# A change to a kernel

A Trainium2 kernel in Tile. Each change is traced through the code before it is run; then its result is given, and at the end why.

## The inputs

From the reference program:

~~~python
D_MODEL = 1024
BATCH = 1
SEQ = 2048
DEPTH = 1
DEC_BATCH = 8
DEC_SEQ = 1
PAST_LEN = 16384
PAGE_SIZE = 128
EPS = 1e-6
D_LRU = D_MODEL
LRU_BLOCKS = 8
LRU_BW = D_LRU // LRU_BLOCKS
LRU_C = 8.0
CONV_W = 4
GLA_HEADS = 4
GLA_DV = D_MODEL // GLA_HEADS
GLA_DK = GLA_DV // 2
GLA_RANK = 16
GLA_TAU = 16.0
GLA_CHUNK = 64
D_GLA = GLA_HEADS * GLA_DV
D_MIX = D_LRU + D_GLA
IN_SIZES = (D_LRU, D_LRU, GLA_HEADS * GLA_DK, GLA_HEADS * GLA_DK, D_GLA, GLA_RANK, D_GLA)
D_IN = sum(IN_SIZES)
SPLITS = [int(s) for s in np.cumsum(IN_SIZES)[:-1]]
kernel_name = "hymba_rglru_gla_adaln_step"
_drawn_inputs = setup_inputs
def setup_inputs(seed: int = 0) -> dict:
    key = jax.random.key(seed)
    ks = jax.random.split(key, 24)
    nrm = lambda k, s, sc: jax.random.normal(k, s, jnp.float32) * sc
    u = jax.random.uniform(ks[14], (DEPTH, D_LRU), jnp.float32, 0.9, 0.999)
    s = u ** (1.0 / LRU_C)
    lru_lambda = jnp.log(s) - jnp.log1p(-s)
    return {
        "x_prompt": nrm(ks[0], (BATCH, SEQ, D_MODEL), 1.0),
        "x_sample": nrm(ks[1], (DEC_BATCH, DEC_SEQ, D_MODEL), 1.0),
        "state_lru_h": nrm(ks[2], (DEPTH, DEC_BATCH, D_LRU), 0.5),
        "state_lru_conv": nrm(ks[3], (DEPTH, DEC_BATCH, CONV_W - 1, D_LRU), 1.0),
        "state_gla": nrm(ks[4], (DEPTH, DEC_BATCH, GLA_HEADS, GLA_DK, GLA_DV), 1.0),
        "c_prompt": nrm(ks[5], (BATCH, D_MODEL), 1.0),
        "c_sample": nrm(ks[6], (DEC_BATCH, D_MODEL), 1.0),
        "g_norm": 1.0 + nrm(ks[7], (DEPTH, D_MODEL), 0.02),
        "w_ada": nrm(ks[8], (DEPTH, D_MODEL, 3 * D_MODEL), 0.5 * D_MODEL ** -0.5),
        "b_ada": nrm(ks[9], (DEPTH, 3 * D_MODEL), 0.02),
        "w_in": nrm(ks[10], (DEPTH, D_MODEL, D_IN), D_MODEL ** -0.5),
        "conv_w": nrm(ks[11], (DEPTH, CONV_W, D_LRU), CONV_W ** -0.5),
        "conv_b": nrm(ks[12], (DEPTH, D_LRU), 0.02),
        "w_gate_x": nrm(ks[13], (DEPTH, LRU_BLOCKS, LRU_BW, LRU_BW), LRU_BW ** -0.5),
        "b_gate_x": nrm(ks[15], (DEPTH, D_LRU), 0.02),
        "w_gate_a": nrm(ks[16], (DEPTH, LRU_BLOCKS, LRU_BW, LRU_BW), LRU_BW ** -0.5),
        "b_gate_a": nrm(ks[17], (DEPTH, D_LRU), 0.02),
        "lru_lambda": lru_lambda,
        "w_gla_g2": nrm(ks[18], (DEPTH, GLA_RANK, GLA_HEADS * GLA_DK), GLA_RANK ** -0.5),
        "b_gla_g2": nrm(ks[19], (DEPTH, GLA_HEADS * GLA_DK), 0.02),
        "g_gla_norm": 1.0 + nrm(ks[20], (DEPTH, GLA_HEADS, GLA_DV), 0.02),
        "w_out": nrm(ks[21], (DEPTH, D_MIX, D_MODEL), D_MIX ** -0.5),
        "g_final": 1.0 + nrm(ks[22], (D_MODEL,), 0.02),
    }
def setup_inputs(seed=0):
    import zlib
    import numpy as np
    out = dict(_drawn_inputs(seed))
    spreads = {}
    factors = {'b_gate_x': 8.0, 'b_gate_a': 8.0, 'b_gla_g2': 5.926, 'g_gla_norm': 8.0, 'g_final': 2.796}
    for name, (base, spread) in spreads.items():
        noise = np.random.default_rng([zlib.crc32(name.encode()), seed]).standard_normal(out[name].shape)
        drawn = base * np.exp(spread * noise) if base else spread * noise
        out[name] = __import__('jax').numpy.asarray(drawn.astype(out[name].dtype))
    for name, factor in factors.items():
        out[name] = (out[name] * factor).astype(out[name].dtype)
    return out
~~~

## The kernel

This version passes the check below. Parts that the changes do not touch are left out, as marked.

~~~python
import heapq
from contextlib import ExitStack, contextmanager
import concourse.bass as bass
import concourse.tile as tile
from concourse import mybir
from concourse._compat import with_exitstack
F32 = mybir.dt.float32
F32R = mybir.dt.float32r
I32 = mybir.dt.int32
AF = mybir.ActivationFunctionType
OP = mybir.AluOpType
P = 128
D = 1024
KT = D // P
T = 2048
TH = T // 2
NS = 8
H = 4
DK = 128
DV = 256
RANK = 16
EPS = 1e-6
# ... lines 23 to 25 left out
NROW = 46
KM = 16
PAD, PAD_XP, PAD_WO = 16, 32, 32
SEGS = (((0, 512), (512, 512)), ((0, 384), (384, 384), (768, 264)))
HEADS = (3, 0, 1, 2)
LRU_TILES = ((0,), (1, 2), (3, 4), (5, 6, 7))
def dram(ap, off, pattern):
    return bass.AP(tensor=ap.tensor, offset=ap.offset + off, ap=pattern)
@with_exitstack
def hybrid_kernel(ctx, tc, i, o):
    nc = tc.nc
    V, S, G, PE, SP = nc.vector, nc.scalar, nc.gpsimd, nc.tensor, nc.sync
    const = ctx.enter_context(tc.tile_pool(name="const", bufs=1))
    dpool = ctx.enter_context(tc.tile_pool(name="dpool", bufs=1, space=bass.MemoryType.DRAM))
    psum = ctx.enter_context(tc.tile_pool(name="psum", bufs=1, space=bass.MemoryType.PSUM))
    def acc():
        return psum.tile([P, 512], F32, tag="acc", name="acc", bufs=4)
    def tps():
        return psum.tile([P, 512], F32, tag="tp", name="tp", bufs=2)
    mixd = dpool.tile([16, P, 16, P], F32, tag="mixd", name="mixd")
    gated = dpool.tile([P, 256], F32, tag="gated", name="gated")
    vsd = dpool.tile([H, NS, DV], F32, tag="vsd", name="vsd")
    ident = const.tile([P, P], F32, name="ident")
    p1 = ExitStack()
    cp = p1.enter_context(tc.tile_pool(name="cp", bufs=1))
    hnp = p1.enter_context(tc.tile_pool(name="hnp", bufs=1))
    wp = p1.enter_context(tc.tile_pool(name="wp", bufs=2))
    xp = p1.enter_context(tc.tile_pool(name="xp", bufs=2))
    xp.tile([P, PAD_XP], F32, name="pad", bufs=1)
    jp = xp.tile([P, 512], I32, tag="f512", name="jp")[:, :P]
    G.iota(jp, pattern=[[1, P]], base=0, channel_multiplier=-1)
    V.tensor_scalar(ident, jp, 0.0, None, op0=OP.is_equal)
    stT = const.tile([P, KT, 20], F32, name="stT")
    mixs = const.tile([P, 16, NS], F32, name="mixs")
    sel4 = const.tile([P, NS], F32, name="sel4")
    sel2 = const.tile([P, 2, NS], F32, name="sel2")
# ... lines 62 to 64 left out
    mask = cp.tile([P, 1, P], F32, name="mask")
    V.tensor_scalar(mask[:, 0], jp, 0.0, None, op0=OP.is_ge)
    jc = cp.tile([P, 1], I32, name="jc")
    V.tensor_copy(jc, jp[:, 0:1])
    am = cp.tile([P, 4, P], F32, name="am")
    V.memset(am, 0.0)
    amh = cp.tile([P, 4, P], F32R, name="amh")
    aml = cp.tile([P, 4, P], F32R, name="aml")
    vecT = cp.tile([P, KT, NROW], F32, name="vecT")
    sc = cp.tile([P, KT, 32], F32, tag="sc", name="sc")
    V.memset(sc, 0.0)
    Gm = cp.tile([P, KT, 9], F32, name="Gm")
    Sh = cp.tile([P, KT, 9], F32, name="Sh")
    gsc = cp.tile([P, KT], F32, name="gsc")
    hbx = cp.tile([P, KT], F32, name="hbx")
    hba = cp.tile([P, KT], F32, name="hba")
    lc2 = cp.tile([P, KT], F32, name="lc2")
    lc4 = cp.tile([P, KT], F32, name="lc4")
    St = [cp.tile([P, DV], F32, name=f"S{h}") for h in range(H)]
    xac = cp.tile([P, KT, 3], F32, name="xac")
    hc = cp.tile([P, KT], F32, name="hc")
    g2s = cp.tile([P, H * DK], F32R, name="g2s")
# ... lines 87 to 89 left out
    def in_order():
        traced = nc.cur_bb.bb.instructions
        before = {id(x) for x in traced}
        yield
        for x in list(traced):
            if id(x) in before or x.engine == SP.engine:
                continue
            if x.engine in last:
                tc.add_manual_dep(x, last[x.engine].name, mybir.DependencyInfo(
                    mybir.DependencyClass.NoSync, mybir.DependencyReason.DATA), reason="in_order")
            last[x.engine] = x
    def rsqrt(pool, out, ss, n, rows, scale):
        y = pool.tile([P, 16], F32, tag="rs_y", name="rs_y", bufs=1)[:rows, :n]
        t = pool.tile([P, 16], F32, tag="rs_t", name="rs_t", bufs=1)[:rows, :n]
        x = pool.tile([P, 16], F32, tag="rs_x", name="rs_x", bufs=1)[:rows, :n]
        V.tensor_scalar(x, ss, scale, EPS, op0=OP.mult, op1=OP.add)
        V.tensor_scalar(t.bitcast(I32), x.bitcast(I32), 1, None, op0=OP.logical_shift_right)
        V.tensor_scalar(y.bitcast(I32), t.bitcast(I32), -1, 0x5F3759DF, op0=OP.mult, op1=OP.add)
        for it in range(3):
            V.tensor_tensor(t, y, y, op=OP.mult)
            V.scalar_tensor_tensor(t, t, -0.5, x, op0=OP.mult, op1=OP.mult)
            V.scalar_tensor_tensor(out if it == 2 else y, t, 1.5, y, op0=OP.add, op1=OP.mult)
    gls = hnp.tile([P, TH + NS], F32R, name="gls")
    for c in (0, 512, TH + NS - 512):
        S.copy(gls[:, c:c + 512], am)
    hnp.tile([P, PAD], F32, name="pad")
    hh = hnp.tile([P, KT, TH + 64], F32R, name="hh")
    hl = hnp.tile([P, KT, TH + 64], F32R, name="hl")
    def square_sum(pool, out, x, m, n, tag="f512"):
        junk = pool.tile([P, 1024], mybir.dt.bfloat16, tag=tag, name="junk", bufs=2)
        S.activation(junk[:m, :n], x, AF.Square, accum_out=out)
    def squares(pool, xt, m=P, tag="f512", ss=None, j0=0):
        if ss is None:
            ss = pool.tile([P, 4], F32, tag="ss", name="ss", bufs=2)
        for j, x in enumerate(xt, j0):
            square_sum(pool, ss[:m, j:j + 1], x[:m], m, D, tag)
        return ss
    def scales(pool, ss, n, m=P):
        rs = pool.tile([P, 4], F32, tag="rs", name="rs", bufs=2)
        rsqrt(pool, rs[:m, :n], ss[:m, :n], n, m, 1.0 / D)
        return rs
    def times(xt, rs, m=P, j0=0):
        for j, x in enumerate(xt, j0):
            V.tensor_scalar(x[:m], x[:m], rs[:m, j:j + 1], None, op0=OP.mult)
    def normalize(pool, xt, m=P, tag="f512"):
        times(xt, scales(pool, squares(pool, xt, m, tag), len(xt), m), m)
    def modulate(xt, g, kts):
        c = slice(g * 256, (g + 1) * 256)
        for k2 in range(kts[0], kts[1], 2):
            pt = tps().rearrange("p (k t) -> p k t", k=2)
            f = xp.tile([P, 2, 256], F32, tag="f512", name="hnf")
# ... lines 141 to 148 left out
    def turn(xt, k):
        pt = tps()
        for m, kt in enumerate(k):
            for j, x in enumerate(xt):
                PE.transpose(pt[:, (m * len(xt) + j) * P:(m * len(xt) + j + 1) * P], x[:, kt * P:(kt + 1) * P], ident)
        return pt
    def apply(pt, t0, k, m):
        c = slice(t0 * P, (t0 + m) * P)
        f = xp.tile([P, 512], F32, tag="f512", name="hnf")
        w = m * P
        for j, kt in enumerate(k):
            S.activation(f[:, j * w:(j + 1) * w], pt[:, j * w:(j + 1) * w], AF.Identity,
                         scale=Gm[:, kt, 8:9], bias=Sh[:, kt, 8:9])
        h, l = [y[:, k[0]:k[-1] + 1, c] for y in (hh, hl)]
        f = f.rearrange("p (k t) -> p k t", t=w)
        G.tensor_scalar(h, f, 1.0, 0.0, op0=OP.mult, op1=OP.add)
        V.tensor_tensor(l, f, h.bitcast(F32), op=OP.subtract)
    def hn_load(g):
        xt = []
        for j in range(2):
            q = 2 * g + j
            if q in (0, 1, 7):
                x = xp.tile([P, TH + NS], F32, tag="xt", name="xt")[:, :D]
            elif q == 2:
                x = gp.tile([P, D], F32, tag="on", name="xo")
            else:
                x = gp.tile([P, D], F32, tag="vh" if q < 5 else "vl", name="xv", bufs=2)
            t0 = TH + q * P
            SP.dma_start(x, i["x_prompt"][0, t0:t0 + P])
            xt.append(x)
        normalize(xp, xt)
        return xt
    fs = cp.tile([P, KT, NS], F32, name="fs")
    def modulate_samples(pool, xn):
        pt = tps()[:, :64].rearrange("p (k b) -> p k b", b=NS)
        for kt in range(KT):
            PE.transpose(pt[:, kt], xn[:NS, kt * P:(kt + 1) * P], ident[:NS, :NS])
        V.tensor_tensor(fs, pt, Gm[:, :, :NS], op=OP.mult)
        V.tensor_tensor(fs, fs, Sh[:, :, :NS], op=OP.add)
    def hn_sample():
        c = slice(TH, TH + NS)
        V.tensor_copy(hh[:, :, c], fs)
        V.tensor_tensor(hl[:, :, c], fs, hh[:, :, c].bitcast(F32), op=OP.subtract)
    parts = {}
    stores, splits = [], []
    def weights(col, n, k0=0, nk=KT, samples=False, both=None, later=False):
        q = 48 if n == DV else 0
        c = slice(q, q + nk * n)
        if both is None:
            both = wp.tile([P, 2, 1088], F32R, tag="w", name="w", bufs=3)
        hi, lo = [both[:, j, c].rearrange("p (k n) -> p k n", n=n) for j in range(2)]
        known = (col, k0) in parts
        raw = None
        if samples or not known:
            raw = wp.tile([P, 1088], F32, tag="wr", name="wr")[:, :nk * n].rearrange("p (k n) -> p k n", n=n)
            SP.dma_start(raw, i["w_in"][0, k0 * P:(k0 + nk) * P, col:col + n].rearrange("(k p) n -> p k n", p=P))
        split = [lambda: S.copy(hi, raw),
                 lambda: V.tensor_tensor(lo, raw, hi.bitcast(F32), op=OP.subtract)]
        if known:
            SP.dma_start(both[:, :, c].bitcast(F32), parts[col, k0])
        else:
            splits.extend(split)
            if not later:
                split_parts()
            parts[col, k0] = dpool.tile([P, 2, nk * n], F32, tag=f"w{col}_{k0}", name="parts")
            stores.append((parts[col, k0], both[:, :, c].bitcast(F32)))
            if not later:
                store_parts()
        return hi, lo, raw
    def split_parts(n=2):
        for _ in range(n):
            splits.pop(0)()
    def store_parts():
        while stores:
            SP.dma_start(*stores.pop(0))
    def value_weights(h, samples):
        n = DV + (RANK if h == HEADS[0] else 0)
        return [weights(V0 + h * DV, n, k0, 4, samples) for k0 in (0, 4)]
    drips = []
    def drip():
        if drips:
            drips.pop(0)()
    def value_mm(ps, c, w, n, kts):
        for kt in range(*kts):
            hi, lo, _ = w[kt // 4]
            PE.matmul(ps, hh[:, kt, c], hi[:, kt % 4], start=kt == 0, stop=False)
            PE.matmul(ps, hh[:, kt, c], lo[:, kt % 4], start=False, stop=False)
            PE.matmul(ps, hl[:, kt, c], hi[:, kt % 4], start=False, stop=kt == KT - 1)
            if kt % 2:
                drip()
    begun = {}
    def begin_values(tts, kts):
        for tt in tts:
            if tt not in begun:
                begun[tt] = acc()
            value_mm(begun[tt][:, :DV + RANK], slice(tt * P, (tt + 1) * P), wv0, DV + RANK, kts)
    stx = ExitStack()
    st = stx.enter_context(tc.tile_pool(name="start", bufs=1))
    def x_pair(n):
        x = st.tile([P, 2, D], F32, tag=f"x{n % 2}", name="x")
        return [x[:, 0], x[:, 1]]
    xt0 = x_pair(0) + x_pair(1)
    def load_x(t):
        SP.dma_start(xt0[t], i["x_prompt"][0, t * P:(t + 1) * P])
    crow = st.tile([P, D], F32, tag="crow", name="crow")[:9]
    rows = st.tile([NROW, D], F32, tag="rows", name="rows")
    g2r = st.tile([48, 512], F32, name="g2r")
    bsc = st.tile([P, KT], F32, name="bsc")
    def load_rows(q, rws):
        for r, n, w, src in rws:
            q.dma_start(rows[r:r + n, :w], src)
    def vectors(a, b):
        pv = tps().rearrange("p (k r) -> p k r", r=64)
        for kt in range(KT):
            PE.transpose(pv[:, kt, :b], rows[:b, kt * P:(kt + 1) * P], ident[:b, :b])
        V.tensor_copy(vecT[:, :, a:b], pv[:, :, a:b])
    def constants():
# ... lines 266 to 268 left out
        la = st.tile([P, KT], F32, name="la")
        lb = st.tile([P, KT], F32, name="lb")
# ... lines 271 to 274 left out
        V.tensor_tensor(la, lb, la, op=OP.subtract)
        V.tensor_scalar(lc2, la, 4.0, None, op0=OP.mult)
        V.tensor_scalar(lc4, la, -2.0, None, op0=OP.mult)
    def rank_weights():
        g2h = st.tile([48, 512], F32R, name="g2h")
        ml = st.tile([P, 2], F32, name="ml")
        V.tensor_scalar(ml[:, 0:1], jc, -float(RANK), None, op0=OP.is_le)
        V.tensor_scalar(ml[:, 1:2], jc, -2.0 * RANK, None, op0=OP.is_gt)
        V.tensor_tensor(ml[:, 0:1], ml[:, 0:1], ml[:, 1:2], op=OP.mult)
        V.tensor_scalar(ml[:, 1:2], ml[:, 0:1], -1.0, 1.0, op0=OP.mult, op1=OP.add)
        V.tensor_copy(g2h, g2r)
        V.tensor_tensor(g2r, g2r, g2h.bitcast(F32), op=OP.subtract)
        V.tensor_scalar(g2r, g2r, ml[:48, 0:1], None, op0=OP.mult)
        V.scalar_tensor_tensor(g2s[:48], g2h.bitcast(F32), ml[:48, 1:2], g2r, op0=OP.mult, op1=OP.add)
    with tc.tile_pool(name="ada", bufs=1, side="right") as ap:
        wa = []
        def load_ada(c, kts=(0, 4)):
            for kt in kts:
                for n in range(2):
                    w = ap.tile([P, 4, 256], F32, tag="wada", name="wada", bufs=8)
                    SP.dma_start(w, dram(i["w_ada"], kt * P * 3 * D + n * D + c * 256,
                                         [[3 * D, P], [P * 3 * D, 4], [1, 256]]))
                    wa.append(w)
# ... lines 298 to 321 left out
        pa = psum.tile([P, 4, P], F32, tag="kv", name="pa", bufs=1)
        def ada(c, kts):
            for kt in range(*kts):
                for q in range(2):
                    for n in range(2):
                        g = 2 * q + n
                        PE.matmul(pa[32 * g:32 * g + 32, c], sc[:, kt],
                                  wa[4 * c + kt // 4 * 2 + n][:, kt % 4, q * P:(q + 1) * P],
                                  start=kt == 0, stop=kt == KT - 1)
        def ada_end(c):
            ar = st.tile([P, P], F32, tag="ar", name="ar", bufs=2)
            V.tensor_copy(ar, pa[:, c])
            pt = psum.tile([P, 512], F32, tag="o", name="pt", bufs=1)[:, :P]
            PE.transpose(pt, ar, ident)
            pt = pt.rearrange("p (k n r) -> p k n r", k=2, n=2)
            k = slice(2 * c, 2 * c + 2)
            V.tensor_tensor(Sh[:, k], pt[:, :, 0, :9], vecT[:, k, R_BADA:R_BADA + 1].to_broadcast([P, 2, 9]), op=OP.add)
            V.tensor_tensor(Gm[:, k], pt[:, :, 1, :9], bsc[:, k, None].to_broadcast([P, 2, 9]), op=OP.add)
            V.tensor_tensor(Gm[:, k], Gm[:, k], vecT[:, k, R_GN:R_GN + 1].to_broadcast([P, 2, 9]), op=OP.mult)
# ... lines 341 to 377 left out
    xt0 = [None] * 4 + [xp.tile([P, TH + NS], F32, tag="xt", name="xt")[:, :D] for t in range(2)] + x_pair(1)
# ... lines 379 to 382 left out
    wkq0.append(weights(Q0 + HEADS[0] * DK, DK, both=st.tile([P, 2, D], F32R, tag="x0", name="wq"), later=True))
    xsr = st.tile([P, D], F32, tag="crow", name="xsr")
# ... lines 385 to 389 left out
        def evict(tt, ps):
            hi, lo = vh[tt // 4][:, tt % 4], vl[tt // 4][:, tt % 4]
            S.copy(hi, ps[:, :DV])
            V.tensor_tensor(lo, ps[:, :DV], hi.bitcast(F32), op=OP.subtract)
            return low_rank(ps[:, DV:n], slice(0, P), tt * P, st)
        def second(g, u):
            x = xt0[4 + 2 * g:6 + 2 * g]
            apply(turn(x, (2 * u, 2 * u + 1)), 4 + 2 * g, (2 * u, 2 * u + 1), 2)
        def pair(a, kts):
            for kt in range(*kts):
                for tt in (a, a + 1):
                    if tt not in begun:
                        begun[tt] = acc()
                    value_mm(begun[tt][:, :n], slice(tt * P, (tt + 1) * P), wv0, n, (kt, kt + 1))
# ... lines 404 to 412 left out
            def middle():
                rs = scales(st, ss, 2)
                for f in ranks:
                    f()
                times(xt0[4:6], rs)
                split_parts()
# ... lines 419 to 440 left out
        def rest():
            for f in ranks:
                f()
        return v, prep, rest
    gpx = ExitStack()
    gp = gpx.enter_context(tc.tile_pool(name="gp", bufs=1, side="right", reuse_waits="tile"))
    lp = None
    def open_lp():
        nonlocal lp
        stx.close()
        lp = p1.enter_context(tc.tile_pool(name="lp", bufs=1, reuse_waits="tile"))
    def project(w, c0, n, mid=None):
        hi, lo, _ = w
        ps = acc()
# ... lines 455 to 464 left out
    def spill(y, ct, half, c0, n):
        npr = min(n, TH - c0)
        t0 = (half * TH + c0) // P
        (G if half == 1 and ct in LRU_TILES[3][1:] else S).dma_start(
            mixd[t0:t0 + npr // P, :, ct].rearrange("t p c -> p t c"),
            y[:, :npr].rearrange("p (t c) -> p t c", c=P))
        if npr < n:
            V.tensor_copy(mixs[:, ct, :NS], y[:, npr:n])
    pend = []
    clock = [0, 0]
    def after(units, fn, gla=False):
        clock[1] += 1
        heapq.heappush(pend, (clock[0] + units, clock[1], fn, gla))
    def tick(units=1.0):
        clock[0] += units
        while pend and pend[0][0] <= clock[0]:
            heapq.heappop(pend)[2]()
    def flush():
        while pend:
            heapq.heappop(pend)[2]()
    def flush_gla():
        while any(e[3] for e in pend):
            e = min(e for e in pend if e[3])
            pend.remove(e)
            heapq.heapify(pend)
            e[2]()
    def ada_gate():
        pg = acc()
        def step(kt):
            ws = [xp.tile([P, TH + NS], F32, tag="xt", name="xt")[:, :D] for _ in range(2)]
            for n, w in enumerate(ws):
                SP.dma_start(w, i["w_ada"][0, (kt + n) * P:(kt + n + 1) * P, 2 * D:])
            def mm():
                for n in (1, 0):
                    for g in range(4):
                        PE.matmul(pg[32 * g:32 * g + 32, :256], sc[:, kt + n], ws[n][:, g * 256:(g + 1) * 256],
                                  start=kt == 0 and n == 1, stop=kt == KT - 2 and n == 0)
                if kt + 2 < KT:
                    step(kt + 2)
                else:
                    gr = xp.tile([P, 512], F32, tag="f512", name="gr")[:, :256]
                    S.copy(gr, pg[:, :256])
                    SP.dma_start(gated, gr)
            after(3, mm)
        step(0)
    def low_rank(src, r, t0, pool=None):
        m = r.stop - r.start
        g48 = (pool or gp).tile([P, 48], F32R, tag="g48", name="g48", bufs=4 if pool else 2)
# ... lines 513 to 516 left out
        def turn48():
            if q == 0:
                pt48[0] = tps()
            PE.transpose(pt48[0][:48, q * P:q * P + m], g48[r].bitcast(F32), ident[r, r])
            if q == 3 or t0 == TH:
                V.tensor_copy(gls[:48, t0 - q * P:t0 + m], pt48[0][:48, :q * P + m])
        return turn48
    pt48 = [None]
    def sample_values(h, w, n):
        n4 = n // 4
        vs = gp.tile([P, DV], F32, tag="os", name="vs")
        ps = acc()
# ... lines 529 to 543 left out
    def new_values():
        return [[gp.tile([P, 4, DV], F32R, tag=tag, name=tag, bufs=2) for _ in range(2)] for tag in ("vh", "vl")]
# ... lines 546 to 550 left out
        for tt in range(8):
# ... lines 552 to 567 left out
    def decay(h, c0, n):
        ps = acc()
        PE.matmul(ps[:, :n], g2s[:, h * DK:(h + 1) * DK], gls[:, c0:c0 + n], start=True, stop=True)
        ps = ps[:, :n]
        b2 = vecT[:, h, R_BG2:R_BG2 + 1]
        xb = gp.tile([P, 512], F32, tag="xb", name="xb", bufs=3)[:, :n]
        e = gp.tile([P, 512], F32, tag="e", name="e", bufs=2)[:, :n]
        S.activation(e, ps, AF.Abs, bias=b2)
        V.tensor_scalar(xb, ps, b2, 0.0, op0=OP.add, op1=OP.min)
        S.activation(e, e, AF.Exp, scale=-1.0)
        S.activation(e, e, AF.Ln, bias=1.0)
        V.tensor_tensor(xb, xb, e, op=OP.subtract)
        return xb
    def gla_decay(half, h, s, begin=None, b=None):
# ... lines 582 to 589 left out
        if npr < n:
            smp = gp.tile([P, 3, NS], F32, tag="smp", name="smp")
# ... lines 592 to 595 left out
        f = gp.tile([P, 8], F32, tag="f", name="f", bufs=3)
# ... lines 597 to 600 left out
        mid = gp.tile([P, 4], F32, tag="mid", name="mid")
# ... lines 602 to 604 left out
        e2 = gp.tile([P, 512], F32, tag="e", name="e", bufs=2)
# ... lines 606 to 624 left out
    def gla_start(half, h, s, prep):
        qi, ki, f, _ = prep
# ... lines 627 to 641 left out
        kT = [xp.tile([P, 512], F32R, tag="f512", name="kTh"), gp.tile([P, 512], F32R, tag="kTl", name="kTl")]
        S.copy(kT[0][:, :nch * P], pk[:, :nch * P])
        V.tensor_tensor(kT[1][:, :nch * P], pk[:, :nch * P], kT[0][:, :nch * P].bitcast(F32), op=OP.subtract)
        on = gp.tile([P, 4, DV], F32, tag="on", name="on")
        ss = gp.tile([P, 4], F32, tag="oss", name="oss")
# ... lines 647 to 649 left out
    def gla_chunk(half, h, s, c, prep, run, v):
        qi, _, f, _ = prep
        kT, on, ss = run
        first = half == 0 and s == 0 and c == 0
        t = slice(c * P, (c + 1) * P)
        pkv = psum.tile([P, 512], F32, tag="kv", name="pkv", bufs=1)[:, :DV]
        tt = SEGS[half][s][0] // P + c
# ... lines 657 to 660 left out
        po = psum.tile([P, 512], F32, tag="o", name="po", bufs=1)[:, :DV]
# ... lines 662 to 672 left out
    def gla_norm(nch, run):
        _, on, ss = run
        rs = gp.tile([P, 4], F32, tag="ors", name="ors")
        rsqrt(gp, rs[:, :nch], ss[:, :nch], nch, P, 1.0 / DV)
        for c in range(nch):
            V.tensor_scalar(on[:, c], on[:, c], rs[:, c:c + 1], None, op0=OP.mult)
    def sample_state(h, smp, b0, st, done):
        if b0 == 0:
            st[:] = [cp.tile([P, NS, 32], F32, tag="sc", name="qm"), gp.tile([P, DV], F32, tag="os", name="os")]
            V.memset(st[0], 0.0)
        qm = st[0]
        vb = xp.tile([P, 4, DV], F32, tag="xt", name="xt")
        SP.dma_start(vb, dram(vsd, (h * NS + b0) * DV, [[0, P], [DV, 4], [1, DV]]))
        s0 = xp.tile([P, 4, DV], F32, tag="xt", name="xt")
# ... lines 687 to 694 left out
    def sample_out(h, b0, st, s0, done):
        qm, os_ = st
        po = psum.tile([P, 512], F32, tag="o", name="po", bufs=1)[:, :DV]
# ... lines 698 to 703 left out
        V.tensor_tensor(os_, os_, po, op=OP.add)
        ss = gp.tile([P, 4], F32, tag="oss2", name="oss2")
        rs = gp.tile([P, 4], F32, tag="ors2", name="ors2")
# ... lines 707 to 710 left out
    def silu2(w, c0, n):
        ps = project(w, c0, n)
        z = lp.tile([P, 512], F32, tag="zs", name="zs", bufs=4)[:, :n]
        S.activation(z, ps, AF.Tanh, scale=0.5)
        V.scalar_tensor_tensor(z, z, 1.0, ps, op0=OP.add, op1=OP.mult)
        return z
# ... lines 717 to 755 left out
        def finish(s):
            if (s, 1) not in zs or (s == 2 and os_[0] is None):
                after(1, lambda: finish(s), True)
                return
            gla_out(half, h, s, prep[s, "run"][1], os_[0] if s == 2 else None, [zs[s, 0], zs[s, 1]])
        def sample(smp, b0):
            sample_state(h, smp, b0, state, lambda: os_.__setitem__(0, state[1]))
# ... lines 763 to 789 left out
    def lru_units(half, last_a=None):
# ... lines 791 to 794 left out
        def t_(tag, dt=F32, extra=0):
            return lp.tile([P, TH + NS + extra], dt, tag=tag, name=tag)
# ... lines 797 to 819 left out
        def gates(t, ss):
# ... lines 821 to 824 left out
            for s in ss:
                c0, sn = SEGS[half][s]
                c = slice(c0, c0 + sn)
                for g, (out, bias) in enumerate(((tx, hbx), (tg, hba))):
                    ps = acc()[:, :sn]
                    PE.matmul(ps, wgh[:, g], xh[:, c], start=True, stop=False)
                    PE.matmul(ps, wgh[:, g], xl[:, c], start=False, stop=False)
                    PE.matmul(ps, wgl[:, g], xh[:, c], start=False, stop=True)
                    S.activation(out[:, c], ps, AF.Tanh, bias=bias[:, j:j + 1], scale=0.5)
            if ss[-1] < len(SEGS[half]) - 1:
                return
            a = last_a() if last_a else t_("xl")
# ... lines 837 to 847 left out
            else:
# ... lines 849 to 851 left out
                V.tensor_copy(stT[:, j, 12:20], h[:, sm])
            res.append(h)
        def out(j, s, h, z):
            if not h:
                after(1, lambda: out(j, s, h, z))
                return
            c0, sn = SEGS[half][s]
            V.scalar_tensor_tensor(z, h[0][:, c0:c0 + sn], 0.5, z, op0=OP.mult, op1=OP.mult)
            spill(z, j, half, c0, sn)
        class Tile:
            pass
        def xa_load(j):
# ... lines 864 to 866 left out
            wg = lp.tile([P, 2, 2, P], F32R, tag="wg", name="wg", bufs=2)
# ... lines 868 to 871 left out
            raw = lp.tile([P, 2, P], F32, tag="wgr", name="wgr")
            SP.dma_start(raw[:, 0], i["w_gate_x"][0, j])
            SP.dma_start(raw[:, 1], i["w_gate_a"][0, j])
            S.copy(t.wgh, raw)
            V.tensor_tensor(t.wgl, raw, t.wgh.bitcast(F32), op=OP.subtract)
            parts[j] = dpool.tile([P, 2, 2, P], F32, tag=f"wg{j}", name="parts")
            SP.dma_start(parts[j], wg.bitcast(F32))
            return t
        def xa_unit(t, s):
# ... lines 881 to 892 left out
            if last_a is None:
                after(3 if j == LRU_TILES[3][-1] else 2, lambda: gates(t, [s]))
            elif s == len(SEGS[half]) - 1:
                after(3 if j == LRU_TILES[3][-1] else 2, lambda: gates(t, range(s + 1)))
        def za_load(t):
            t.wz = weights(ZA + t.j * P, P)
        def za_unit(t, s):
            c0, sn = SEGS[half][s]
            z = silu2(t.wz, c0, sn)
            after(2, lambda: out(t.j, s, t.res, z))
            tick()
        return xa_load, xa_unit, za_load, za_unit
    def lru(half, js):
        xa_load, xa_unit, za_load, za_unit = lru_units(half)
        ss = range(len(SEGS[half]))
        for j in js:
            t = xa_load(j)
            for s in ss:
                xa_unit(t, s)
            za_load(t)
            for s in ss:
                za_unit(t, s)
    def lru_last_a(js):
# ... lines 916 to 922 left out
        for s in range(2):
            xa_unit(t, s)
            za_unit(t, s)
            for g in range(2 * s, 2 * s + 2):
                for k in range(0, KT, 2):
                    drips.append(lambda g=g, k=k: modulate(xt[g], g, (k, k + 2)))
                if g == 0:
                    drips.append(lambda: xt.append(hn_load(3)))
        drips.append(hn_sample)
    for k, h in enumerate(HEADS):
        gla_head(0, h, wv0 if k == 0 else None)
        if k == 0:
            ada_gate()
        if k < 3:
            lru(0, LRU_TILES[k])
        else:
            lru_last_a(LRU_TILES[k])
    for k, h in enumerate(HEADS):
        gla_head(1, h)
        lru(1, LRU_TILES[k][:1] if k == 3 else LRU_TILES[k])
    flush_gla()
    gpx.close()
    mp = ctx.enter_context(tc.tile_pool(name="mp", bufs=1, side="right", reuse_waits="tile"))
    mixes = {}
    order = [k for k in range(KM) if k not in LRU_TILES[3][1:]] + list(LRU_TILES[3][1:])
    place = {k: q for q, k in enumerate(order)}
    runs = [[], []]
    for q, k in enumerate(order):
        r = runs[q // 8]
        if r and r[-1][-1][1] == k - 1:
            r[-1].append((q, k))
        else:
            r.append([(q, k)])
    woh, wol = {}, {}
    woh[order[0]] = mp.tile([P, D], F32R, name="woh_first")
    wol[order[0]] = mp.tile([P, D], F32R, name="wol_first")
    def load_mix(tt, pool, raw, pieces=((0, 8), (8, KM))):
        mh = pool.tile([P, KM, P], F32R, tag="mh", name="mh", bufs=1)
        ml = pool.tile([P, KM, P], F32R, tag="ml", name="ml", bufs=1)
        mr = []
        for q in (0, 8):
            mr.append(raw())
            for p in runs[q // 8]:
                n = len(p)
                SP.dma_start(mr[-1][:, p[0][0] - q:p[0][0] - q + n], mixd[tt, :, p[0][1]:p[0][1] + n])
        for a, b in pieces:
            r = mr[a // 8][:, a % 8:b - a // 8 * 8]
            S.copy(mh[:, a:b], r)
            V.tensor_tensor(ml[:, a:b], r, mh[:, a:b].bitcast(F32), op=OP.subtract)
        mixes[tt] = mh, ml
    def mix_raw():
        return mp.tile([P, D], F32, tag="raw", name="mr", bufs=2).rearrange("p (k t) -> p k t", t=P)
    raws = {}
    pss = tps()
    def load_wo(k, pool=mp, tag="raw", bufs=2):
        raws[k] = pool.tile([P, D], F32, tag=tag, name="raw", bufs=bufs)
        SP.dma_start(raws[k], i["w_out"][0, k * P:(k + 1) * P])
    def split_wo(q):
        k = order[q]
        S.copy(woh[k], raws[k])
        V.tensor_tensor(wol[k], raws[k], woh[k].bitcast(F32), op=OP.subtract)
    def sample_mm(q):
        for g in (2, 3, 0, 1) if q % 2 else ():
            k = order[q - 1 + g // 2]
            n = g % 2
            PE.matmul(pss[32 * g:32 * g + NS], mixs[:, k], raws[k][:, n * 512:(n + 1) * 512],
                      start=q < 2, stop=q >= KM - 2)
    load_mix(0, mp, mix_raw)
    load_wo(order[0])
    split_wo(0)
    sample_mm(0)
    for q in (1, 2):
        load_wo(order[q])
        sample_mm(q)
    xa_load, xa_unit, za_load, za_unit = lru_units(
        1, lambda: xp.tile([P, TH + NS], F32, tag="xt", name="xt"))
    ts = []
    for j in LRU_TILES[3][1:]:
        ts.append(xa_load(j))
        for q in range(3):
            xa_unit(ts[-1], q)
# ... lines 1004 to 1009 left out
    wo = ctx.enter_context(tc.tile_pool(name="wo", bufs=1, reuse_waits="tile"))
    def wo_tiles(ks):
        for k in ks:
            woh[k] = wo.tile([P, D], F32R, name=f"woh{k}")
            wol[k] = wo.tile([P, D], F32R, name=f"wol{k}")
    wo.tile([P, PAD_WO], F32, name="pad")
    wo_tiles(order[-2:])
    gbc = wo.tile([P, D], F32, name="gbc")
    gfin = wo.tile([P, D], F32, name="gfin")
    ev = wo.tile([P, 512], F32, name="ev")
    V.memset(ev, 0.0)
    sr = wo.tile([P, D], F32, tag="x", name="x", bufs=3)[:20]
    bgt = wo.tile([P, D], F32, tag="x", name="x", bufs=3)
    gs = wo.tile([P, D], F32, tag="x", name="x", bufs=3)
    for tag, dt, n in (("mr", F32, D), ("mh", F32R, 2 * D), ("ml", F32R, 2 * D)):
        wo.tile([P, n], dt, tag=tag, name="place", bufs=1)
    wo_tiles(order[1:-2])
    def gate_bias():
        SP.dma_start(gfin, dram(i["g_final"], 0, [[0, P], [1, D]]))
        SP.dma_start(gbc.rearrange("p (g n) -> p g n", g=4), dram(gated, 8 * 256, [[0, P], [32 * 256, 4], [1, 256]]))
        SP.dma_start(gs[:NS].rearrange("p (g n) -> p g n", g=4), dram(gated, 0, [[256, NS], [32 * 256, 4], [1, 256]]))
        SP.dma_start(bgt, dram(i["b_ada"], 2 * D, [[0, P], [1, D]]))
        V.tensor_tensor(gbc, gbc, bgt, op=OP.add)
        V.tensor_tensor(gs[:NS], gs[:NS], bgt[:NS], op=OP.add)
    def mix_raw1():
        return wo.tile([P, D], F32, tag="mr", name="mr", bufs=1).rearrange("p (k t) -> p k t", t=P)
    def mm3(ps, tt, k, c, first, last):
        mh, ml = mixes[tt]
        q = place[k]
        PE.matmul(ps, mh[:, q], woh[k][:, c], start=first, stop=False)
        PE.matmul(ps, mh[:, q], wol[k][:, c], start=False, stop=False)
        PE.matmul(ps, ml[:, q], woh[k][:, c], start=False, stop=last)
    halves = (slice(0, 512), slice(512, D))
    lasts = (slice(0, 512), slice(512, 768), slice(768, D))
    class Out:
        def __init__(self, tt, m=P):
            self.m = m
            self.x = wo.tile([P, D], F32, tag="x", name="x", bufs=3)[:m]
            self.r = [wo.tile([P, 512], F32, tag="f512", name="r", bufs=2)[:m] for _ in range(2)]
            self.ss = wo.tile([P, 4], F32, tag="ss", name="ss")[:m]
            self.n = 0
            src = i["x_prompt"][0, tt * P:(tt + 1) * P] if tt < 16 else i["x_sample"].rearrange("b s d -> (b s) d")
            self.dst = o[0][0, tt * P:(tt + 1) * P] if tt < 16 else o[1].rearrange("b s d -> (b s) d")
            SP.dma_start(self.x, src)
        def piece(self, c, ps, g):
            m = self.m
            x, r = self.x[:, c], self.r[c.start // 512][:, c.start % 512:(c.stop - 1) % 512 + 1]
            V.tensor_tensor(r, ps, g[:m, c], op=OP.mult)
            V.tensor_tensor(x, r, x, op=OP.add)
            junk = wo.tile([P, 512], mybir.dt.bfloat16, tag="junk", name="junk")
            S.activation(junk[:m, :c.stop - c.start], x, AF.Square, accum_out=self.ss[:, self.n:self.n + 1])
            V.tensor_tensor(r, x, gfin[:m, c], op=OP.mult)
            if c.stop < D:
                b, q = self.ss[:, 3:4], self.ss[:, self.n:self.n + 1]
                if self.n:
                    V.scalar_tensor_tensor(b, q, 1.0 / D, b, op0=OP.mult, op1=OP.add)
                else:
                    V.tensor_scalar(b, q, 1.0 / D, EPS, op0=OP.mult, op1=OP.add)
            self.n += 1
        def finish(self):
            m, b, ss = self.m, self.ss[:, 3:4], self.ss[:, self.n - 1:self.n]
            v = wo.tile([P, 1], F32, tag="v", name="v")[:m]
            y = wo.tile([P, 1], F32, tag="y", name="y")[:m]
            t = wo.tile([P, 1], F32, tag="t", name="t")[:m]
# ... lines 1074 to 1080 left out
            V.tensor_scalar(self.r[1], self.r[1], y, None, op0=OP.mult)
            for c, r in zip(halves, self.r):
                SP.dma_start(self.dst[:, c], r)
    def state_outputs():
        for n in range(2):
            pt = tps()
            for k in range(4):
                PE.transpose(pt[:20, k * P:(k + 1) * P], stT[:, n * 4 + k], ident)
            S.copy(sr[:, n * 512:(n + 1) * 512], pt[:20])
        SP.dma_start(o[3][0, 0], sr[0:3])
        SP.dma_start(o[2][0], sr[3:4])
        SP.dma_start(o[6][0, :, 2], sr[4:12])
        SP.dma_start(o[5][0], sr[12:20])
        SP.dma_start(o[6][0, :, 0:2], i["state_lru_conv"][0, :, 1:3])
    ps = {(tt, n): acc() for tt in range(2) for n in range(2)}
    done = [0, 0]
    for q, k in enumerate(order):
        if q > 2:
            load_wo(k, *((wo, "mr", 1) if q % 3 == 2 else ()))
            sample_mm(q)
        if q:
            split_wo(q)
        if q == 8:
            state_outputs()
        if q == 1:
            load_mix(1, wo, mix_raw1)
        for tt, z1 in ((0, q + 1), (1, q + 1 - 2)):
            for z in range(done[tt], z1 if tt in mixes else 0):
                for n in range(2):
                    mm3(ps[tt, n], tt, order[z], halves[n], z == 0, z == KM - 1)
                done[tt] = z + 1
    gate_bias()
    for z in range(done[1], KM):
        for n in range(2):
            mm3(ps[1, n], 1, order[z], halves[n], z == 0, z == KM - 1)
    load_mix(2, mp, mix_raw, ((0, 8), (8, KM)))
    x = Out(0)
    for n in range(2):
        x.piece(halves[n], ps[0, n], gbc)
    x.finish()
    for g in range(4):
        r = slice(32 * g, 32 * g + NS)
        (S.copy if g % 2 else V.tensor_copy)(ev[r], pss[r])
    x = Out(16, NS)
    for n in range(2):
        pt = tps()
        PE.matmul(pt[:NS], sel2[:, n], ev, start=True, stop=True)
        x.piece(halves[n], pt[:NS], gs)
    x.finish()
    x = Out(1)
    for n in range(2):
        x.piece(halves[n], ps[1, n], gbc)
    x.finish()
    load_mix(3, wo, mix_raw)
    for tt in range(2, 16):
        x = Out(tt)
        for c in lasts if tt == 15 else halves:
            pt = acc()[:, :c.stop - c.start]
            for q, k in enumerate(order):
                mm3(pt, tt, k, c, q == 0, q == KM - 1)
            x.piece(c, pt, gbc)
        x.finish()
        if tt + 2 < 16:
            load_mix(tt + 2, wo if tt % 2 else mp, mix_raw)
_INS = ["x_prompt", "x_sample", "state_lru_h", "state_lru_conv", "state_gla", "c_prompt", "c_sample",
        "g_norm", "w_ada", "b_ada", "w_in", "conv_w", "conv_b", "w_gate_x", "b_gate_x", "w_gate_a",
        "b_gate_a", "lru_lambda", "w_gla_g2", "b_gla_g2", "g_gla_norm", "w_out", "g_final"]
_OUTS = [(1, 2048, 1024), (8, 1, 1024), (1, 1, 1024), (1, 1, 3, 1024), (1, 1, 4, 128, 256),
         (1, 8, 1024), (1, 8, 3, 1024), (1, 8, 4, 128, 256)]
def build(shapes):
    import concourse.bacc as bacc
    nc = bacc.Bacc("TRN2", target_bir_lowering=False, num_devices=1)
    ins = {n: nc.dram_tensor(f"in_{n}_dram", shapes[n], F32, kind="ExternalInput").ap() for n in _INS}
    outs = [nc.dram_tensor(f"out_{k}_dram", s, F32, kind="ExternalOutput").ap() for k, s in enumerate(_OUTS)]
    with tile.TileContext(nc) as tc:
        hybrid_kernel(tc, ins, outs)
    return nc
def kernel(**inputs):
    import numpy as np
    from concourse.bass_utils import run_bass_kernel_spmd
    arrays = {f"in_{n}_dram": np.ascontiguousarray(inputs[n]) for n in _INS}
    nc = build({n: inputs[n].shape for n in _INS})
    r = run_bass_kernel_spmd(nc, [arrays], core_ids=[0])
    return tuple(r.results[0][f"out_{k}_dram"] for k in range(len(_OUTS)))
~~~

## The check

Each version is built for the chip and then run in the instruction-level simulator with its race detector on. The run must end, and the outputs must be finite and agree with the reference within bounds. A version can fail by a data race, a semaphore race, a deadlock, NaN or inf, wrong values, a read of memory that it has not written, or a refusal by the build. The simulator fills memory that was never written with NaN and refuses most reads of bytes that still belong to an earlier tile. Tile gives a tile its slot at its first write; tiles of one tag take their slots in the order in which the code first writes them, while other ready work may be reordered; a deadlock over slots is found when the kernel is built.

## Change 1, to the kernel above

~~~diff
--- before.py
+++ after.py
@@ -87,12 +87,12 @@
     S.copy(g2s, am)
     last = {}
     @contextmanager
-    def in_order():
+    def in_order(sp=False):
         traced = nc.cur_bb.bb.instructions
         before = {id(x) for x in traced}
         yield
         for x in list(traced):
-            if id(x) in before or x.engine == SP.engine:
+            if id(x) in before or x.engine == SP.engine and not sp:
                 continue
             if x.engine in last:
                 tc.add_manual_dep(x, last[x.engine].name, mybir.DependencyInfo(
@@ -954,9 +954,10 @@
         else:
             r.append([(q, k)])
     woh, wol = {}, {}
-    woh[order[0]] = mp.tile([P, D], F32R, name="woh_first")
-    wol[order[0]] = mp.tile([P, D], F32R, name="wol_first")
-    def load_mix(tt, pool, raw, pieces=((0, 8), (8, KM))):
+    for k in order[:2]:
+        woh[k] = mp.tile([P, D], F32R, name=f"woh{k}")
+        wol[k] = mp.tile([P, D], F32R, name=f"wol{k}")
+    def load_mix(tt, pool, raw, pieces=((0, 8), (8, KM - 2), (KM - 2, KM))):
         mh = pool.tile([P, KM, P], F32R, tag="mh", name="mh", bufs=1)
         ml = pool.tile([P, KM, P], F32R, tag="ml", name="ml", bufs=1)
         mr = []
@@ -964,17 +965,21 @@
             mr.append(raw())
             for p in runs[q // 8]:
                 n = len(p)
-                SP.dma_start(mr[-1][:, p[0][0] - q:p[0][0] - q + n], mixd[tt, :, p[0][1]:p[0][1] + n])
-        for a, b in pieces:
+                (G if tt < 2 and p[0][1] in LRU_TILES[3][1:] else SP).dma_start(mr[-1][:, p[0][0] - q:p[0][0] - q + n], mixd[tt, :, p[0][1]:p[0][1] + n])
+        def split(a, b):
             r = mr[a // 8][:, a % 8:b - a // 8 * 8]
             S.copy(mh[:, a:b], r)
             V.tensor_tensor(ml[:, a:b], r, mh[:, a:b].bitcast(F32), op=OP.subtract)
         mixes[tt] = mh, ml
+        if tt == 1:
+            return [lambda p=p: split(*p) for p in pieces]
+        for p in pieces:
+            split(*p)
     def mix_raw():
-        return mp.tile([P, D], F32, tag="raw", name="mr", bufs=2).rearrange("p (k t) -> p k t", t=P)
+        return mp.tile([P, D], F32, tag="raw", name="mr", bufs=4).rearrange("p (k t) -> p k t", t=P)
     raws = {}
     pss = tps()
-    def load_wo(k, pool=mp, tag="raw", bufs=2):
+    def load_wo(k, pool=mp, tag="raw", bufs=4):
         raws[k] = pool.tile([P, D], F32, tag=tag, name="raw", bufs=bufs)
         SP.dma_start(raws[k], i["w_out"][0, k * P:(k + 1) * P])
     def split_wo(q):
@@ -987,13 +992,15 @@
             n = g % 2
             PE.matmul(pss[32 * g:32 * g + NS], mixs[:, k], raws[k][:, n * 512:(n + 1) * 512],
                       start=q < 2, stop=q >= KM - 2)
+    load_wo(order[0])
+    load_wo(order[1])
     load_mix(0, mp, mix_raw)
-    load_wo(order[0])
     split_wo(0)
-    sample_mm(0)
-    for q in (1, 2):
-        load_wo(order[q])
-        sample_mm(q)
+    split_wo(1)
+    def second_rows():
+        sample_mm(1)
+        load_wo(order[2])
+    after(4, second_rows)
     xa_load, xa_unit, za_load, za_unit = lru_units(
         1, lambda: xp.tile([P, TH + NS], F32, tag="xt", name="xt"))
     ts = []
@@ -1008,22 +1015,39 @@
     flush()
     p1.close()
     wo = ctx.enter_context(tc.tile_pool(name="wo", bufs=1, reuse_waits="tile"))
-    def wo_tiles(ks):
-        for k in ks:
+    def wo_tiles(*qs):
+        for k in [order[q] for q in qs]:
             woh[k] = wo.tile([P, D], F32R, name=f"woh{k}")
             wol[k] = wo.tile([P, D], F32R, name=f"wol{k}")
+    def places(tag, n, bufs=1, dt=F32):
+        for _ in range(bufs):
+            wo.tile([P, n], dt, tag=tag, name="place", bufs=bufs)
+    def gap(n):
+        wo.tile([P, n], F32, tag=f"gap{len(gaps)}", name="gap")
+        gaps.append(n)
+    gaps = []
     wo.tile([P, PAD_WO], F32, name="pad")
-    wo_tiles(order[-2:])
-    gbc = wo.tile([P, D], F32, name="gbc")
+    places("mr", D, 3)
+    places("mh", 2 * D, 1, F32R)
     gfin = wo.tile([P, D], F32, name="gfin")
-    ev = wo.tile([P, 512], F32, name="ev")
-    V.memset(ev, 0.0)
     sr = wo.tile([P, D], F32, tag="x", name="x", bufs=3)[:20]
     bgt = wo.tile([P, D], F32, tag="x", name="x", bufs=3)
     gs = wo.tile([P, D], F32, tag="x", name="x", bufs=3)
-    for tag, dt, n in (("mr", F32, D), ("mh", F32R, 2 * D), ("ml", F32R, 2 * D)):
-        wo.tile([P, n], dt, tag=tag, name="place", bufs=1)
-    wo_tiles(order[1:-2])
+    wo_tiles(10, 11, 12, 13, 14, 15, 8)
+    places("f512", 512, 2)
+    gap(192)
+    wo_tiles(2)
+    gap(128)
+    wo_tiles(3)
+    gap(128)
+    places("ml", 2 * D, 1, F32R)
+    gap(64)
+    wo_tiles(4, 9)
+    gbc = wo.tile([P, D], F32, name="gbc")
+    gap(192)
+    wo_tiles(5, 6, 7)
+    ev = wo.tile([P, 512], F32, name="ev")
+    V.memset(ev, 0.0)
     def gate_bias():
         SP.dma_start(gfin, dram(i["g_final"], 0, [[0, P], [1, D]]))
         SP.dma_start(gbc.rearrange("p (g n) -> p g n", g=4), dram(gated, 8 * 256, [[0, P], [32 * 256, 4], [1, 256]]))
@@ -1032,7 +1056,7 @@
         V.tensor_tensor(gbc, gbc, bgt, op=OP.add)
         V.tensor_tensor(gs[:NS], gs[:NS], bgt[:NS], op=OP.add)
     def mix_raw1():
-        return wo.tile([P, D], F32, tag="mr", name="mr", bufs=1).rearrange("p (k t) -> p k t", t=P)
+        return wo.tile([P, D], F32, tag="mr", name="mr", bufs=3).rearrange("p (k t) -> p k t", t=P)
     def mm3(ps, tt, k, c, first, last):
         mh, ml = mixes[tt]
         q = place[k]
@@ -1093,27 +1117,43 @@
         SP.dma_start(o[5][0], sr[12:20])
         SP.dma_start(o[6][0, :, 0:2], i["state_lru_conv"][0, :, 1:3])
     ps = {(tt, n): acc() for tt in range(2) for n in range(2)}
-    done = [0, 0]
-    for q, k in enumerate(order):
-        if q > 2:
-            load_wo(k, *((wo, "mr", 1) if q % 3 == 2 else ()))
-            sample_mm(q)
-        if q:
+    def step(tt, z):
+        for n in range(2):
+            mm3(ps[tt, n], tt, order[z], halves[n], z == 0, z == KM - 1)
+    rows = {q: (wo, "mr", 3) if q in (3, 6, 7, 9, 11, 13, 15) else () for q in range(3, KM)}
+    next_rows = {3: (9, 10), 5: (12,), 7: (11, 13, 14), 9: (15,)}
+    done = 0
+    def load_rows_wo(*qs):
+        for q in qs:
+            load_wo(order[q], *rows[q])
+    with in_order(True):
+        step(0, 0)
+        step(0, 1)
+        raw1 = [mix_raw1(), mix_raw1()]
+        load_rows_wo(4, 5, 3)
+        mix1 = load_mix(1, wo, lambda: raw1.pop(0))
+        load_rows_wo(8)
+        for q in range(2, KM):
             split_wo(q)
-        if q == 8:
-            state_outputs()
-        if q == 1:
-            load_mix(1, wo, mix_raw1)
-        for tt, z1 in ((0, q + 1), (1, q + 1 - 2)):
-            for z in range(done[tt], z1 if tt in mixes else 0):
-                for n in range(2):
-                    mm3(ps[tt, n], tt, order[z], halves[n], z == 0, z == KM - 1)
-                done[tt] = z + 1
+            if q == 4:
+                mix1[0]()
+                load_rows_wo(6, *next_rows[3])
+                mix1[1]()
+            if q == 5:
+                mix1[2]()
+                load_rows_wo(7)
+            for z in range(done, min(q - 3, 2 * q - 8)):
+                step(1, z)
+                done = z + 1
+            step(0, q)
+            if q % 2:
+                sample_mm(q)
+                load_rows_wo(*next_rows.get(q, ()) if q > 3 else ())
+        for z in range(done, KM):
+            step(1, z)
     gate_bias()
-    for z in range(done[1], KM):
-        for n in range(2):
-            mm3(ps[1, n], 1, order[z], halves[n], z == 0, z == KM - 1)
-    load_mix(2, mp, mix_raw, ((0, 8), (8, KM)))
+    state_outputs()
+    load_mix(2, mp, mix_raw)
     x = Out(0)
     for n in range(2):
         x.piece(halves[n], ps[0, n], gbc)
@@ -1149,7 +1189,7 @@
          (1, 8, 1024), (1, 8, 3, 1024), (1, 8, 4, 128, 256)]
 def build(shapes):
     import concourse.bacc as bacc
-    nc = bacc.Bacc("TRN2", target_bir_lowering=False, num_devices=1)
+    nc = bacc.Bacc("TRN2", target_bir_lowering=False, num_devices=1, dynamic_dma_scratch_size=2048)
     ins = {n: nc.dram_tensor(f"in_{n}_dram", shapes[n], F32, kind="ExternalInput").ap() for n in _INS}
     outs = [nc.dram_tensor(f"out_{k}_dram", s, F32, kind="ExternalOutput").ap() for k, s in enumerate(_OUTS)]
     with tile.TileContext(nc) as tc:
~~~

### Trace

1. Hunks in order.
 - `in_order(sp=False)`: SP instructions may now be chained too.
 - Two weight pairs `woh`/`wol` sit in `mp` instead of one.
 - `load_mix` gets three pieces, sends the run of columns 6 and 7 through G for `tt < 2`, and returns closures for `tt == 1`.
 - Tag `raw` in `mp` goes from 2 to 4 buffers.
 - Start-up order changes: rows 0 and 1 are loaded before mix 0, and `second_rows` is deferred by `after(4, ...)`.
 - Pool `wo` gets a new layout with `places`, `gap` and `wo_tiles(*qs)`; `mr` has 3 buffers.
 - The main loop is rewritten inside `in_order(True)`, and `state_outputs` moves behind `gate_bias`.
 - `dynamic_dma_scratch_size=2048`.

2. Orders and runs. `LRU_TILES[3][1:]` is (6, 7), so `order` = 0..5, 8, 9 | 10..15, 6, 7. The runs are [0..5], [8, 9] and [10..15], [6, 7]. Piece (14, 16) gives `mr[1][:, 6:8]` and piece (8, 14) gives `mr[1][:, 0:6]`. With (0, 8), all 16 columns of `mh` and `ml` are covered once. The G DMA moves `mixd[tt, :, 6:8]` into `mr[-1][:, 6:8]`: DRAM to SBUF, same dtype, legal on that queue.

3. Do those G reads follow their writes? For `tt` 0 and 1 the data comes from half 0, spilled on S for all `ct`, since G is chosen only for `half == 1`. Half 1 spills start at t = 8. The reads are traced later and Tile tracks the `mixd` tile, so a semaphore on the spill covers them even though the queue differs. Of the second raw tile, piece (8, 14) reads the SP write and piece (14, 16) the G write; each gets its wait.

4. Is each weight row loaded before it is split? Rows 0, 1 come first and row 2 in `second_rows`. Inside the block: 4, 5, 3; then 8; at q=4 6, 9, 10; at q=5 7, then 12; at q=7 11, 13, 14; at q=9 15. All 16 appear once, each ahead of `split_wo(q)`. `next_rows[3]` is consumed at q=4, and the guard `if q > 3` keeps q=3 from loading it twice. `flush()` stands before `p1.close()`, so `second_rows` has run.

5. Slots of `raw`, four of them. First writes: w0, w1, m0a, m0b, w2, w4, w5, w8, w10, w12, w14.
 - w2 needs a free slot, w0's at the latest: `split_wo(0)` and `sample_mm(1)` both precede it.
 - w4 has w1's at the latest: `sample_mm(1)` and `split_wo(1)` precede it.
 - w5 and w8 have m0a's and m0b's at the latest: mix 0's pieces were split at once.
 - w10 has w2's at the latest: `split_wo(2)`, and `sample_mm(3)` at q=3, before q=4's load.
 - w12 has w4's at the latest: `sample_mm(5)` precedes it. w14 has w5's at the latest: the same call frees it.
No slot waits for a later instruction.

6. Slots of `mr`, three. Although `raw1` is created first, the first writes are w3, m1a, m1b, w6, w9, w7, w11, w13, w15.
 - w6 can take w3's after `sample_mm(3)`; w9 can take m1a's after `mix1[0]()`; w7 can take m1b's after `mix1[1]` and `mix1[2]`.
 - w11 can take w6's after `sample_mm(7)`.
 - w13: w7 is also free then. If the slot of w9 were taken by strict rotation instead, SP would stall until `sample_mm(9)`.
Could that stall close a cycle? `sample_mm(9)` needs w8 and w9, both issued earlier on SP, and the steps ahead of it on PE need rows up to 9. It does not. Were slots rotated by creation, w9 would want m1b's slot, freed by `mix1[2]()` after `split_wo(5)`; row 5 is already loaded, so that closes too.

7. Chains added by `in_order(True)`. Each edge points from an instruction to an earlier traced one on its own engine, `last` included. With steps 5 and 6, program order itself is a valid schedule, so there is no cycle. `second_rows` lies outside the chain but its `raw` write keeps tag order.

8. PE loop by hand.
 - q=2, 3, 4: the range ends at min(-1,-4), min(0,-2), min(1,0); nothing for `tt` 1.
 - q=5: z = 0, 1, after `mix1[2]()`. q=6: z=2. q=9: z=5.
 - q=15: up to 12; the tail runs 12 to 15.
Each bank of `ps[tt, n]` starts at z=0 and stops at z=15; the four are separate `acc` slots, so interleaving clears no foreign bits. Every `woh` used is split earlier: in the loop z ≤ q-4 for `tt` 1, `step(0, q)` stands behind `split_wo(q)`, and the tail follows all splits.

9. `pss`: `sample_mm(1)` starts all four quadrants (groups at 0, 32, 64, 96), and each later odd q accumulates. Under the Trainium skill's PSUM page, a start clears only the bank's written quadrants, so four starts in different quadrants do not harm each other. `stop` comes at q=15. `mixs` for columns 0 and 1 is complete from half 1's earlier tiles; columns 6 and 7 are read only at q=15, after the flush. `pss` holds one `tp` slot and the other serves `state_outputs`.

10. Moved `state_outputs` and tag `x` (3 slots). First writes were sr, gs, bgt; now gs, bgt, sr. Does `Out(16)` need the slot of `gs` that it also reads? Strict rotation by first write would already stall the passing order, whose fifth write would claim gs. With the free pool, `Out(0)` takes bgt's slot after `gate_bias` adds, and `Out(16)` takes that of sr or of `Out(0)`. With rotation by creation, sr and bgt serve. Both close. `stT` is long complete.

11. Space at the end, bytes per partition. `wo`: 128 pad + 12288 mr + 8192 mh + 4096 gfin + 12288 x + 14 pairs 114688 + 4096 f512 + gaps (192+128+128+64+192)·4 = 2816 + 8192 ml + 4096 gbc + 2048 ev + about 1150 small = about 174080. `mp`: 16384 + 16384 + 16384 = 49152. Printed const is 1760. Total about 224990. The limit is 229376 - 2048 less a little, about 227,000. It fits, with about 2 KB for the hidden const lines. With 16 KiB of scratch it would not, so the build argument is part of the plan.

12. Space while `p1` is open: printed parts are cp about 16450, hnp 73824, wp 34816, xp about 12800, lp 13312, const 1760, plus mp 49152, about 202110. About 25,000 remain for the `t_` tiles of at least 4128 each, whose tags are partly left out. Five or six fit; the total cannot be formed.

13. Smaller scratch against G DMAs. A spill of four t-blocks has 512 runs, about 32 per engine; the new loads have 128. At 16 bytes per descriptor, 2048 bytes hold 128 per ring partition. The debugging page warns of hangs from too many descriptors for the carveout; these counts stay well below that. How the builder paces outstanding ones is not stated.

14. Names. `rows` is rebound after `vectors` and `load_rows` have finished. `ev` is zeroed before `pss` is copied in; placeholders for `f512`, `mr`, `mh`, `ml` match later shapes, dtypes and buffer counts. Gap tiles are never read.

15. Weighing. No printed line leads to a fault. The riskiest new access is the `mr` reuse under the chained SP queue; `sample_mm(q)` placed before `load_rows_wo(...)` closes it. Residual risk is the space beside the hidden `lp` tiles and the small scratch. Forecast: the version should pass.

Verdict before the run: it passes the check (chance of passing: 81 in 100).

### Result

The version passed the check. It also gave the right result on a Trainium2 chip.

## Why change 1 passed

A near version deadlocked:

~~~text
DeadlockException: Deadlock detected!
Tile mr_11685 (needed by I-11686, InstDMACopy from kernel.py::968) is waiting for a slot of tag 'mr' (without tag= or offset=, a tile's tag is its name) of pool 'wo' (bufs=3); all of that tag's slots are held by raw_11651, raw_11655, raw_11679.
Tile raw_11739 (needed by I-11740, InstDMACopy from kernel.py::980) is waiting for a slot of tag 'raw' (without tag= or offset=, a tile's tag is its name) of pool 'mp' (bufs=4); all of that tag's slots are held by raw_11649, raw_11653, raw_11665, raw_11703.
If the tiles on a line above must be live at the same time, raise bufs= for their tag or give some of them another tag.
[cut]
~~~

From that version to this one (the hunks that bear on the fault; one other is left out):

~~~diff
--- before.py
+++ after.py
@@ -967,9 +967,13 @@
                 n = len(p)
                 (G if tt < 2 and p[0][1] in LRU_TILES[3][1:] else SP).dma_start(mr[-1][:, p[0][0] - q:p[0][0] - q + n], mixd[tt, :, p[0][1]:p[0][1] + n])
-        for a, b in pieces:
+        def split(a, b):
             r = mr[a // 8][:, a % 8:b - a // 8 * 8]
             S.copy(mh[:, a:b], r)
             V.tensor_tensor(ml[:, a:b], r, mh[:, a:b].bitcast(F32), op=OP.subtract)
         mixes[tt] = mh, ml
+        if tt == 1:
+            return [lambda p=p: split(*p) for p in pieces]
+        for p in pieces:
+            split(*p)
     def mix_raw():
         return mp.tile([P, D], F32, tag="raw", name="mr", bufs=4).rearrange("p (k t) -> p k t", t=P)
@@ -1117,25 +1121,37 @@
         for n in range(2):
             mm3(ps[tt, n], tt, order[z], halves[n], z == 0, z == KM - 1)
-    rows = {q: (wo, "mr", 3) if q % 2 else () for q in range(3, KM)}
-    lag, nrow = 5, 3
-    with in_order():
+    rows = {q: (wo, "mr", 3) if q in (3, 6, 7, 9, 11, 13, 15) else () for q in range(3, KM)}
+    next_rows = {3: (9, 10), 5: (12,), 7: (11, 13, 14), 9: (15,)}
+    done = 0
+    def load_rows_wo(*qs):
+        for q in qs:
+            load_wo(order[q], *rows[q])
+    with in_order(True):
         step(0, 0)
         step(0, 1)
+        raw1 = [mix_raw1(), mix_raw1()]
+        load_rows_wo(4, 5, 3)
+        mix1 = load_mix(1, wo, lambda: raw1.pop(0))
+        load_rows_wo(8)
         for q in range(2, KM):
-            for n in range(nrow, min(q + 6, KM)):
-                load_wo(order[n], *rows[n])
-            nrow = q + 6
             split_wo(q)
             if q == 4:
-                load_mix(1, wo, mix_raw1)
-            if q >= lag:
-                step(1, q - lag)
+                mix1[0]()
+                load_rows_wo(6, *next_rows[3])
+                mix1[1]()
+            if q == 5:
+                mix1[2]()
+                load_rows_wo(7)
+            for z in range(done, min(q - 3, 2 * q - 8)):
+                step(1, z)
+                done = z + 1
             step(0, q)
             if q % 2:
                 sample_mm(q)
-        for q in range(KM - lag, KM):
-            step(1, q)
-        state_outputs()
+                load_rows_wo(*next_rows.get(q, ()) if q > 3 else ())
+        for z in range(done, KM):
+            step(1, z)
     gate_bias()
+    state_outputs()
     load_mix(2, mp, mix_raw)
     x = Out(0)
~~~

The place most likely to break is the three-slot tag `mr`, shared by weight rows and the two raw tiles of mix 1, while `in_order` fixes the order of S, V and PE.

In the near version `rows` put every odd row in `mr`, and rows 3 to 9 were loaded before `load_mix(1, wo, mix_raw1)` at q=4. The message names only `raw_` holders. Rows 3 to 7 are created in turn at q=2, odd ones in `mr` and even ones in `raw`, so the interleaved numbers 11649, 11651, 11653, 11655 are rows 4, 5, 6 and 7. The holders 11651, 11655 and 11679 are then rows 5, 7 and 9. Row 5 is freed only after `split_wo(5)` and `sample_mm(5)`, which are chained behind mix 1's splits and `step(1, 0)`. Those need the waiting `mr` tile: a cycle. The second line is likely row 12 waiting behind rows 4, 6, 8 and 10 in `raw`.

Here row 5 is in `raw`, and `load_rows_wo(4, 5, 3)` followed at once by `load_mix(1, ...)` leaves only row 3 in `mr` beside the two mix tiles. Splits are deferred, and each later `mr` row is loaded when a slot's last reader already precedes it in the code: `sample_mm(3)`, `mix1[0]()`, `mix1[2]()`, `sample_mm(7)`, `sample_mm(9)`.

The deciding rule comes from the message and code: a tile cannot wait for a slot whose last reader is chained behind that tile's own readers.

The trace in hindsight. Step 6 decided it: its sequence row 3, two mix tiles, then rows 6, 9, 7, 11, 13, 15 recounts correctly, as does step 5's for `raw`.

Step 13 counts a spill that G never issues in "A spill of four t-blocks has 512 runs". The product is right for four blocks, but G spills only for `half == 1`, whose longest segment is 384 columns: three blocks, 384 runs, 24 per engine rather than 32. Its conclusion is only strengthened.

Step 12 rested on left-out `t_` tags and step 13 on unknown pacing of the descriptor ring. The build settles the space. The right result on the chip settles the smaller scratch for this kernel as run.

To carry over. When rows and other tiles share a tag inside a chained engine order, list that tag's first writes in code order and check that each reused slot's last reader on every chained engine is traced before the new tile's first write.
